# A change to a kernel

A Trainium2 kernel in Tile for eight cores. Each change is traced through the code before it is run; then its result is given, and at the end why.

## The inputs

From the reference program:

~~~python
D_MODEL = 1024
BATCH = 1
SEQ = 256
DEPTH = 2
N_A_LAYERS = DEPTH // 2
N_B_LAYERS = DEPTH - N_A_LAYERS
HEAD_DIM = 64
DIFF_HEADS = D_MODEL // (2 * HEAD_DIM)
MOBA_HEADS = D_MODEL // HEAD_DIM
D_FF = 2816
ROPE_THETA = 10000.0
MOBA_BLOCK = 256
MOBA_TOPK = 3
DIFF_Q_CHUNK = 128
MOBA_Q_CHUNK = 64
FFN_RESIDUAL_SCALE = 0.5
NORM_EPS = 1e-6
kernel_name = "yoco_diffattn_moba_macaron_sandwich"
_drawn_inputs = setup_float32
def setup_float32(seed: int = 0) -> dict:
    key = jax.random.key(0)
    ks = jax.random.split(key, 16)
    f32 = jnp.float32
    nrm = lambda k, shape, s: jax.random.normal(k, shape, f32) * s
    gain = lambda k, shape: 1.0 + 0.05 * jax.random.normal(k, shape, f32)
    return {
        "x": jax.random.normal(ks[0], (BATCH, SEQ, D_MODEL), f32),
        "ffn_norm": gain(ks[1], (DEPTH, 2, 2, D_MODEL)),
        "ffn_w_in": nrm(ks[2], (DEPTH, 2, D_MODEL, 2 * D_FF), D_MODEL ** -0.5),
        "ffn_w_out": nrm(ks[3], (DEPTH, 2, D_FF, D_MODEL), D_FF ** -0.5),
        "mix_norm": gain(ks[4], (DEPTH, 2, D_MODEL)),
        "diff_w_qkv": nrm(ks[5], (N_A_LAYERS, D_MODEL, 3 * D_MODEL), D_MODEL ** -0.5),
        "diff_lambda": nrm(ks[6], (N_A_LAYERS, 4, HEAD_DIM), 0.1),
        "diff_subln": gain(ks[7], (N_A_LAYERS, 2 * HEAD_DIM)),
        "diff_w_o": nrm(ks[8], (N_A_LAYERS, D_MODEL, D_MODEL), D_MODEL ** -0.5),
        "kv_norm": gain(ks[9], (D_MODEL,)),
        "kv_w": nrm(ks[10], (D_MODEL, 2 * D_MODEL), D_MODEL ** -0.5),
        "moba_w_q": nrm(ks[11], (N_B_LAYERS, D_MODEL, D_MODEL), D_MODEL ** -0.5),
        "moba_w_o": nrm(ks[12], (N_B_LAYERS, D_MODEL, D_MODEL), D_MODEL ** -0.5),
    }
def setup_float32(seed=0):
    import zlib
    import numpy as np
    out = dict(_drawn_inputs(seed))
    spreads = {}
    factors = {}
    for name, (base, spread) in spreads.items():
        noise = np.random.default_rng([zlib.crc32(name.encode()), seed]).standard_normal(out[name].shape)
        drawn = base * np.exp(spread * noise) if base else spread * noise
        out[name] = __import__('jax').numpy.asarray(drawn.astype(out[name].dtype))
    for name, factor in factors.items():
        out[name] = (out[name] * factor).astype(out[name].dtype)
    return out
def setup_inputs():
    return {k: jnp.asarray(v).astype(jnp.bfloat16) for k, v in setup_float32(0).items()}
~~~

## The kernel

This version passes the check below. Lines that stand in the diff are not repeated here, as marked.

~~~python
import numpy as np
from contextlib import ExitStack
from concourse import mybir, bass
BF = mybir.dt.bfloat16
F32 = mybir.dt.float32
ALU = mybir.AluOpType
ACT = mybir.ActivationFunctionType
AX = mybir.AxisListType
GROUPS = [list(range(8))]
CORES = ("core_a", "core_b", "hbm")
D = 1024
FF = 352
# ... lines 13 to 18 stand in the diff
        "diff_w_o": (None, CORES, None),
        "moba_w_q": (None, None, CORES),
        "moba_w_o": (None, CORES, None),
    }
def rope_np():
    pos = np.arange(256, dtype=np.float32)
    inv = (1.0 / (10000.0 ** (np.arange(0, 64, 2, dtype=np.float32) / 64))).astype(np.float32)
    ang = pos[:, None] * inv[None, :]
    ang = np.concatenate([ang, ang], -1)
    c, s = np.cos(ang), np.sin(ang)
    s = s.copy()
    s[:, :32] *= -1.0
    t = np.stack([np.stack([c * 0.125, c], 1), np.stack([s * 0.125, s], 1)], 1)
    return np.ascontiguousarray(t.reshape(2, 128, 256).transpose(1, 0, 2).astype(np.float32))
def kernel(tc, ins, outs):
    nc = tc.nc
    v, s, pe, gp = nc.vector, nc.scalar, nc.tensor, nc.gpsimd
    import ml_dtypes
    cst = np.zeros((128, 128 + 256 + 16 + 8), np.float32)
    cst[:, 0:128] = np.eye(128)
    m = np.zeros((128, 256), np.float32)
    i = np.arange(128)
    m[:, 128:] = np.where(i[None, :] <= i[:, None], 0.0, -1e30)
    cst[:, 128:384] = m
    cst[np.arange(128), 384 + np.arange(128) % 16] = 1.0
    cst[:, 400:408] = 1.0
    cst_d = nc.inline_tensor(cst.astype(ml_dtypes.bfloat16), name="cst_tab")
    cf = np.zeros((128, 16 + 128 + 8), np.float32)
    cf[0:16, 0:16] = np.eye(16)
    cf[:, 16:144] = 1.0
    cf[:, 144:147] = np.array([4.0, 2.0, 0.0]) / D
    cf[:, 147:150] = np.array([-0.5, -1.0, 0.0])
    cf_d = nc.inline_tensor(cf, name="cf_tab")
    rope_d = nc.inline_tensor(rope_np(), name="rope_tab")
    with ExitStack() as st:
        W = st.enter_context(tc.sbuf_pool(name="wts", bufs=1))
        K = st.enter_context(tc.sbuf_pool(name="keep", bufs=1))
        T = st.enter_context(tc.sbuf_pool(name="tmp", bufs=2))
# ... lines 57 to 85 stand in the diff
        wqkv = W.tile([128, 8, 3, 128], BF, name="wqkv")
        wo = W.tile([128, D], BF, name="wo")
# ... lines 88 to 127 stand in the diff
        ones = cb[:, 400:401]
        id16 = cfs[0:16, 0:16]
        ones16 = cfs[0:16, 16:144]
        vk = cfs[:, 144:147]
        vp_ = cfs[:, 147:150]
        qz = [[K.tile([128, 2, 128], BF, name=f"qz{a}{g}") for g in range(2)] for a in range(2)]
        kT = K.tile([128, 256], BF, name="kT")
        vv_ = [K.tile([128, 128], BF, name=f"v{g}") for g in range(2)]
        kT2 = K.tile([128, 256], BF, name="kT2")
        vv2 = [K.tile([128, 2, 128], BF, name=f"v2{g}") for g in range(2)]
        for t_ in vv2 + qz[0] + qz[1]:
            gp.memset(t_[:], 0.0)
        def rs3(ss, n, k, name):
            vv = T.tile([n, 2], F32, tag=f"rv{n}", name=name + "v")
            v.scalar_tensor_tensor(out=vv[:, 0:k], in0=ss.to_broadcast([n, k]) if k > 1 else ss, scalar=EPS * D, in1=vk[:n, 0:k], op0=ALU.add, op1=ALU.mult)
            r = T.tile([n, 2], F32, tag=f"rr{n}", name=name + "r")
            gp.tensor_tensor(out=r[:, 0:k], in0=vv[:, 0:k], in1=vp_[:n, 0:k], op=ALU.pow)
            return r
        def rs1(ss, n, scale, name):
            vv = T.tile([n, 1], F32, tag=f"sv{n}", name=name + "v")
            v.tensor_scalar(out=vv[:], in0=ss, scalar1=scale, scalar2=EPS, op0=ALU.mult, op1=ALU.add)
# ... lines 149 to 161 stand in the diff
            ss = T.tile([128, 1], F32, tag="xss", name="xss")
# ... lines 163 to 178 stand in the diff
            s.copy(out=xr[:], in_=tp[:])
            xres[g] = xr
        nlam = K.tile([128, 1], F32, name="nlam")
        def lam():
            lp = K.tile([128, 2, 64], F32, name="lp")
            lv4 = lamv[:].rearrange("p (a b) d -> p a b d", b=2)
            v.tensor_tensor(out=lp[:], in0=lv4[:, :, 0, :], in1=lv4[:, :, 1, :], op=ALU.mult)
            ls = K.tile([128, 2], F32, name="ls")
            v.tensor_reduce(out=ls[:], in_=lp[:], axis=AX.X, op=ALU.add)
# ... lines 188 to 199 stand in the diff
            semi[0] += 1
            inc = cc.remote_dma_broadcast_einops(dst[:], src, remote_sem=sm, **kw)
# ... lines 202 to 278 stand in the diff
                s.copy(out=xs[:, 0:512], in_=tp[:, 0:512])
                v.tensor_copy(xs[:, 512:1024], tp[:, 512:1024])
                bcast(recv_o[g], xs[:], repeat="R p f -> S (R p) f")
                nc.sync.dma_start(out=outs[0][0, g * 128:(g + 1) * 128, :], in_=recv_o[g][:])
# ... lines 283 to 300 stand in the diff
            t2 = T.tile([128, nh, 64], F32, tag=f"t2{nh}", name=name + "2")
            cs, sn = tab
            rc = r[:, 0:1]
            v.scalar_tensor_tensor(out=t1[:], in0=ps, scalar=rc, in1=cs, op0=ALU.mult, op1=ALU.mult)
            for e in range(2):
                o = slice(e * 32, e * 32 + 32)
                i_ = slice(32 - e * 32, 64 - e * 32)
                v.scalar_tensor_tensor(out=t2[:, :, o], in0=ps[:, :, i_], scalar=rc, in1=sn[:, :, o], op0=ALU.mult, op1=ALU.mult)
            v.tensor_tensor(out=out, in0=t1[:], in1=t2[:], op=ALU.add)
        def tab(g, q):
            tb = rope[:, g].rearrange("p (a q d) -> p a q d", a=2, q=2)
# ... lines 312 to 318 stand in the diff
            nm = T.tile([128, 2], F32, tag="nm", name="nm")
            v.tensor_reduce(out=nm[:], in_=sc[:, :, :nk], axis=AX.X, op=ALU.max, negate=True)
            sm = T.tile([128, 2], F32, tag="sm", name="sm")
            pr = T.tile([128, 2, 256], BF, tag="pr", name="pr")
            for h in range(2):
                s.activation(out=pr[:, h, :nk], in_=sc[:, h, :nk], func=ACT.Exp, bias=nm[:, h:h + 1], scale=1.0, accum_out=sm[:, h:h + 1])
            rc = T.tile([128, 2], F32, tag="rc", name="rc")
            v.reciprocal(out=rc[:], in_=sm[:])
            return pr, rc
        def diag(col, name):
            d = T.tile([128, 128], BF, tag="dg", bufs=4, name=name)
            v.tensor_scalar(out=d[:], in0=ident, scalar1=col, scalar2=None, op0=ALU.mult)
            return d
# ... lines 332 to 338 stand in the diff
                    s.activation(out=o, in_=y[:], func=ACT.Copy, scale=1.0 if scale is None else scale)
                elif scale is None:
                    v.tensor_copy(o, y[:])
                else:
                    v.tensor_scalar(out=o, in0=y[:], scalar1=scale, scalar2=None, op0=ALU.mult)
            a2a(recv_a[b][g], ys[:])
        def qz_ev(qT, src):
# ... lines 346 to 352 stand in the diff
            psv = ps[:, 0:256].rearrange("p (h d) -> p h d", d=64)
# ... lines 354 to 425 stand in the diff
            oT = T.tile([128, 128], BF, tag="oT", name="oT2")
            v.tensor_copy(oT[:], op[:])
            yield
            y_out(b, g, oT, wo2, None)
        def post(k, half):
            t = hpost if half else gT
            return t[:, :, k].unsqueeze(2).to_broadcast([128, 8, 16])
        posts = [post(1, True), post(9, False), post(3, True), post(5, True), post(11, False), post(7, True)]
        def main(b, g):
            if b in (0, 2, 3, 5):
                n = {0: 0, 2: 1, 3: 2, 5: 3}[b]
                h = None if b == 0 else recv_h[b - 1][g]
                r = r0[g] if b == 0 else recv_r[b - 1][g]
                yield from ffn(b, n, g, h, r)
            elif b == 1:
                yield from diff(b, g, recv_h[0][g], recv_r[0][g])
# ... lines 442 to 480 stand in the diff
            pass
~~~

## The check

Each version is built for the chip and then run in the instruction-level simulator with its race detector on. The run must end, and the outputs must be finite and agree with the reference within bounds. A version can fail by a data race, a semaphore race, a deadlock, NaN or inf, wrong values, a read of memory that it has not written, or a refusal by the build. The simulator fills memory that was never written with NaN and refuses most reads of bytes that still belong to an earlier tile. Tile gives a tile its slot at its first write; tiles of one tag take their slots in the order in which the code first writes them, while other ready work may be reordered; a deadlock over slots is found when the kernel is built.

## Change 1, to the kernel above

~~~diff
--- before.py
+++ after.py
@@ -13,6 +13,7 @@
 EPS = 1e-6
 LAM_INIT = 0.2
 KS = (128, 128, 96)
+LIM = 3
 def input_shard_spec():
     return {
         "ffn_w_out": (None, None, CORES, None),
@@ -57,29 +58,33 @@
         P = st.enter_context(tc.psum_pool(name="ps", bufs=1))
         def pt(shape, dt, tag, bufs, name):
             return P.tile(shape, dt, tag=tag, bufs=bufs, name=name)
-        def gu(shape, dt, name):
-            return pt(shape, dt, "gu", 4, name)
+        def gu(shape, dt, name, tag="gate"):
+            return pt(shape, dt, tag, 2 if tag in ("y", "st") else 1, name)
         recv_a = [[K.tile([128, D], BF, name=f"ra{b}_{g}") for g in range(2)] for b in range(6)]
         recv_h = [[K.tile([128, 128, 8], BF, name=f"rh{b}_{g}") for g in range(2)] for b in range(5)]
         recv_r = [[K.tile([128, 1 if b in (0, 3) else 2], F32, name=f"rr{b}_{g}") for g in range(2)] for b in range(5)]
         recv_o = [K.tile([128, D], BF, name=f"ro{g}") for g in range(2)]
         allrecv = [t[:] for q in (recv_a, recv_h, recv_r) for r in q for t in r] + [t[:] for t in recv_o]
+        warm = K.tile([128, 256], BF, name="warm")
+        v.memset(warm[:], 0.0)
+        tw = K.tile([128, 1], F32, name="tw")
+        s.activation(out=tw[:], in_=warm[:, 0:1], func=ACT.Tanh)
+        def dummy(n):
+            t = gu([128, 256], F32, "dum", "y")
+            for _ in range(n):
+                pe.matmul(t[:], lhsT=warm[:, 0:128], rhs=warm[:], start=True, stop=True)
         xt = [K.tile([128, D], BF, name=f"xt{g}") for g in range(2)]
         for g in range(2):
             nc.sync.dma_start(out=xt[g][:], in_=ins["x"][0, g * 128:(g + 1) * 128, :])
         cb = K.tile([128, 408], BF, name="cb")
         nc.scalar.dma_start(out=cb[:], in_=cst_d[:, :])
-        gr = K.tile([14, D], BF, name="gr")
-        v.memset(gr[:], 0.0)
-        nc.scalar.dma_start(out=gr[0:8, :], in_=ins["ffn_norm"].rearrange("a b c d -> (a b c) d"))
+        ga = K.tile([8, D], BF, name="ga")
+        nc.scalar.dma_start(out=ga[:], in_=ins["ffn_norm"].rearrange("a b c d -> (a b c) d"))
         pid = nc.partition_id()
         cc = st.enter_context(tc.collective(replica_groups=GROUPS, shared_outs=allrecv, sems=34))
         sems = list(cc.sems)
         cfs = K.tile([128, 152], F32, name="cfs")
         nc.scalar.dma_start(out=cfs[:], in_=cf_d[:, :])
-        nc.scalar.dma_start(out=gr[8:12, :], in_=ins["mix_norm"].rearrange("a b d -> (a b) d"))
-        nc.scalar.dma_start(out=gr[12:13, :], in_=ins["kv_norm"].rearrange("(a d) -> a d", a=1))
-        nc.scalar.dma_start(out=gr[13:14, 0:128], in_=ins["diff_subln"][:, :])
         xo = [K.tile([16, D], BF, name=f"xo{g}") for g in range(2)]
         w_in = [W.tile([128, 8, 2, FF], BF, name=f"w_in{n}") for n in range(4)]
         w_out = [W.tile([128, 3, D], BF, name=f"w_out{n}") for n in range(4)]
@@ -88,40 +93,50 @@
         wkv = W.tile([128, 8, 2, 128], BF, name="wkv")
         wq2 = W.tile([128, 8, 128], BF, name="wq2")
         wo2 = W.tile([128, D], BF, name="wo2")
-        def load_in(n):
+        loads = []
+        def ld(out, in_, lim):
+            i_ = nc.sync.dma_start(out=out, in_=in_)
+            if lim:
+                tc.add_manual_dep(i_.ins, loads[-lim].ins.name, mybir.DependencyInfo(mybir.DependencyClass.Sync, mybir.DependencyReason.DATA))
+            loads.append(i_)
+        def load_in(n, lim, step=1):
             src = ins["ffn_w_in"][n // 2, n % 2].rearrange("(c p) (u f) -> p c u f", p=128, u=2)
-            for c in range(8):
-                nc.sync.dma_start(out=w_in[n][:, c], in_=src[:, c, :, bass.ds(pid * FF, FF)])
-        def load_out(n):
+            for c in range(0, 8, step):
+                ld(w_in[n][:, c:c + step], src[:, c:c + step, :, bass.ds(pid * FF, FF)], lim)
+        def load_out(n, lim):
             src = ins["ffn_w_out"][n // 2, n % 2]
             for k, kk in enumerate(KS):
-                nc.sync.dma_start(out=w_out[n][:kk, k, :], in_=src[k * 128:k * 128 + kk, :])
-        load_in(0)
+                ld(w_out[n][:kk, k, :], src[k * 128:k * 128 + kk, :], lim)
+        def load_qkv(dst, src, nu, lim):
+            src = src.rearrange("(c p) (u f) -> p c u f", p=128, u=nu)
+            for u in range(nu):
+                for h in range(2):
+                    ld(dst[:, h * 4:h * 4 + 4, u, :], src[:, h * 4:h * 4 + 4, u, bass.ds(pid * 128, 128)], lim)
+        load_in(0, 0)
+        load_out(0, 0)
+        gb = K.tile([6, D], BF, name="gb")
+        v.memset(gb[:], 0.0)
         for g in range(2):
             nc.scalar.dma_start(out=xo[g][:], in_=ins["x"][0, bass.ds(pid * 16 + g * 128, 16), :])
+        nc.scalar.dma_start(out=gb[0:4, :], in_=ins["mix_norm"].rearrange("a b d -> (a b) d"))
+        nc.scalar.dma_start(out=gb[4:5, :], in_=ins["kv_norm"].rearrange("(a d) -> a d", a=1))
+        nc.scalar.dma_start(out=gb[5:6, 0:128], in_=ins["diff_subln"][:, :])
         rope = K.tile([128, 2, 256], F32, name="rope")
         nc.scalar.dma_start(out=rope[:], in_=rope_d[:, :, :])
         lamv = K.tile([128, 4, 64], BF, name="lamv")
         nc.scalar.dma_start(out=lamv[:], in_=ins["diff_lambda"][0].rearrange("a d -> (a d)").partition_broadcast(128).rearrange("p (a d) -> p a d", a=4))
-        load_out(0)
-        qsrc = ins["diff_w_qkv"][0].rearrange("(c p) (u f) -> p c u f", p=128, u=3)
-        for u in range(3):
-            for h in range(2):
-                nc.sync.dma_start(out=wqkv[:, h * 4:h * 4 + 4, u, :], in_=qsrc[:, h * 4:h * 4 + 4, u, bass.ds(pid * 128, 128)])
-        nc.sync.dma_start(out=wo[:], in_=ins["diff_w_o"][0])
-        load_in(1)
-        load_out(1)
-        load_in(2)
-        load_out(2)
-        ksrc = ins["kv_w"].rearrange("(c p) (u f) -> p c u f", p=128, u=2)
-        for u in range(2):
-            for h in range(2):
-                nc.sync.dma_start(out=wkv[:, h * 4:h * 4 + 4, u, :], in_=ksrc[:, h * 4:h * 4 + 4, u, bass.ds(pid * 128, 128)])
+        load_qkv(wqkv, ins["diff_w_qkv"][0], 3, LIM)
+        ld(wo[:], ins["diff_w_o"][0], LIM)
+        load_in(1, LIM)
+        load_out(1, LIM)
+        load_in(2, LIM)
+        load_out(2, LIM)
+        load_qkv(wkv, ins["kv_w"], 2, LIM)
         for h in range(2):
-            nc.sync.dma_start(out=wq2[:, h * 4:h * 4 + 4, :], in_=ins["moba_w_q"][0].rearrange("(c p) f -> p c f", p=128)[:, h * 4:h * 4 + 4, :])
-        nc.sync.dma_start(out=wo2[:], in_=ins["moba_w_o"][0])
-        load_in(3)
-        load_out(3)
+            ld(wq2[:, h * 4:h * 4 + 4, :], ins["moba_w_q"][0].rearrange("(c p) f -> p c f", p=128)[:, h * 4:h * 4 + 4, :], LIM)
+        ld(wo2[:], ins["moba_w_o"][0], LIM)
+        load_in(3, LIM)
+        load_out(3, LIM)
         ident = cb[:, 0:128]
         mask = cb[:, 128:384]
         sel = cb[:, 384:400]
@@ -149,13 +164,16 @@
             r = T.tile([n, 1], F32, tag=f"sr{n}", name=name + "r")
             gp.tensor_tensor(out=r[:], in0=vv[:], in1=vp_[:n, 0:1], op=ALU.pow)
             return r
-        gT_ps = pt([128, 8, 16], BF, "r", 2, "gT_ps")
-        for c in range(8):
-            pe.transpose(gT_ps[:, c, 0:14], gr[:, c * 128:(c + 1) * 128], ident[:14, :14])
         gT = K.tile([128, 8, 16], F32, name="gT")
-        v.tensor_copy(gT[:, :, 0:14], gT_ps[:, :, 0:14])
         hpost = K.tile([128, 8, 16], F32, name="hpost")
-        v.tensor_scalar(out=hpost[:, :, 0:14], in0=gT[:, :, 0:14], scalar1=0.5, scalar2=None, op0=ALU.mult)
+        def gains(src, n, off):
+            ps = gu([128, 8, 8], BF, "gT_ps", "st")
+            for c in range(8):
+                pe.transpose(ps[:, c, 0:n], src[:, c * 128:(c + 1) * 128], ident[:n, :n])
+            v.tensor_copy(gT[:, :, off:off + n], ps[:, :, 0:n])
+        def gains2():
+            gains(gb, 6, 8)
+            v.tensor_scalar(out=hpost[:, :, 0:8], in0=gT[:, :, 0:8], scalar1=0.5, scalar2=None, op0=ALU.mult)
         xres = [None, None]
         h0, r0 = [], []
         def start(g):
@@ -163,16 +181,18 @@
             junk = T.tile([128, D], BF, tag="junk", name="junk")
             s.activation(out=junk[:], in_=xt[g][:], func=ACT.Square, accum_out=ss[:])
             h = K.tile([128, 8, 128], BF, name=f"h0_{g}")
-            tp = gu([128, 8, 128], BF, "tp")
+            tp = gu([128, 8, 128], BF, "tp", ("yT", "hp")[g])
             for c in range(8):
                 pe.transpose(tp[:, c, :], xt[g][:, c * 128:(c + 1) * 128], ident)
+            if g == 0:
+                gains(ga, 8, 0)
             for hf in range(2):
                 sl = slice(hf * 4, hf * 4 + 4)
                 v.tensor_tensor(out=h[:, sl], in0=tp[:, sl], in1=gT[:, sl, 0].unsqueeze(2).to_broadcast([128, 4, 128]), op=ALU.mult)
             h0.append(h)
             r0.append(rs3(ss[:], 128, 2, "x0"))
         def own(g):
-            tp = pt([128, 8, 16], BF, "r", 2, "tpo")
+            tp = gu([128, 8, 16], BF, "tpo", "st")
             for c in range(8):
                 pe.transpose(tp[:, c, :], xo[g][:, c * 128:(c + 1) * 128], ident[:16, :16])
             xr = T.tile([128, 8, 16], F32, tag=f"xres{g}", name="xr0")
@@ -188,12 +208,9 @@
             le = K.tile([128, 2], F32, name="le")
             s.activation(out=le[:], in_=ls[:], func=ACT.Exp)
             v.tensor_scalar(out=nlam[:], in0=le[:, 1:2], scalar1=le[:, 0:1], scalar2=-LAM_INIT, op0=ALU.subtract, op1=ALU.add)
-        def fold(wt, k, x=1.0):
-            for c in range(8):
+        def fold(wt, k, cs, x=1.0):
+            for c in cs:
                 v.tensor_scalar(out=wt[:, c], in0=wt[:, c], scalar1=gT[:, c, k:k + 1], scalar2=x, op0=ALU.mult, op1=ALU.mult)
-        def fold_diff():
-            fold(wqkv, 8, 2.0)
-            v.tensor_scalar(out=wo[:], in0=wo[:], scalar1=gT[:, 0, 13:14], scalar2=1.0 - LAM_INIT, op0=ALU.mult, op1=ALU.mult)
         semi = [0]
         def bcast(dst, src, **kw):
             sm = sems[semi[0]]
@@ -202,77 +219,87 @@
             cc.wait_inc(sm, inc, acquire=[dst[:]])
         def a2a(dst, src):
             bcast(dst, src, rearrange="R (S p) f -> S (R p) f")
+        def inproj(n, ts, hvs, u, cs):
+            for c in cs:
+                for t, hv in zip(ts, hvs):
+                    pe.matmul(t[:, :FF], lhsT=hv(c), rhs=w_in[n][:, c, u, :], start=(c == 0), stop=(c == 7))
+        pre0 = {}
+        def first():
+            tags = (("gate", "up"), ("y", "y"))
+            for g in range(2):
+                pre0[g] = [gu([128, 512], F32, "i0", tags[g][u]) for u in range(2)]
+            for c in range(8):
+                for g in range(2):
+                    for u in range(2):
+                        pe.matmul(pre0[g][u][:, :FF], lhsT=h0[g][:, c, :], rhs=w_in[0][:, c, u, :], start=(c == 0), stop=(c == 7))
         def ffn(b, n, g, h, r):
-            def hv(c):
-                return h0[g][:, c, :] if b == 0 else h[:, :, c]
-            gt = gu([128, 512], F32, "gate")
-            up = gu([128, 512], F32, "up")
             if b == 0:
-                for c in range(8):
-                    for u, t in ((0, gt), (1, up)):
-                        pe.matmul(t[:, :FF], lhsT=hv(c), rhs=w_in[n][:, c, u, :], start=(c == 0), stop=(c == 7))
+                gt, up = pre0[g]
             else:
-                for u, t in ((0, gt), (1, up)):
-                    for c in range(8):
-                        pe.matmul(t[:, :FF], lhsT=hv(c), rhs=w_in[n][:, c, u, :], start=(c == 0), stop=(c == 7))
+                gt = gu([128, 512], F32, "gate", "gate")
+                up = gu([128, 512], F32, "up", "up")
+                def mm(t, u, cs):
+                    for c in cs:
+                        pe.matmul(t[:, :FF], lhsT=h[:, :, c], rhs=w_in[n][:, c, u, :], start=(c == 0), stop=(c == 7))
+                mm(gt, 0, range(8))
             th = T.tile([128, FF], F32, tag="th", name="th")
             s.activation(out=th[:], in_=gt[:, :FF], func=ACT.Tanh, scale=r[:, 0:1])
             uu = T.tile([128, FF], F32, tag="uu", name="uu")
             v.scalar_tensor_tensor(out=uu[:], in0=th[:], scalar=1.0, in1=gt[:, :FF], op0=ALU.add, op1=ALU.mult)
+            yield
+            if b:
+                mm(up, 1, range(4))
+            yield
+            if b:
+                mm(up, 1, range(4, 8))
             hid = T.tile([128, FF], BF, tag="hid", name="hid")
-            for lo, hi in ((0, 128), (128, FF)):
-                v.scalar_tensor_tensor(out=hid[:, lo:hi], in0=uu[:, lo:hi], scalar=r[:, 1:2], in1=up[:, lo:hi], op0=ALU.mult, op1=ALU.mult)
-            yield
-            hp = pt([128, 3, 128], BF, "y", 2, "hp")
-            hT = T.tile([128, 3, 128], BF, tag="hT", name="hT")
-            for k, kk in enumerate(KS):
-                pe.transpose(hp[:kk, k, :], hid[:, k * 128:k * 128 + kk], ident)
-                if k == 0:
-                    s.copy(out=hT[:, 0, :], in_=hp[:, 0, :])
-            s.copy(out=hT[:, 1, :], in_=hp[:, 1, :])
-            v.tensor_copy(hT[:96, 2, :], hp[:96, 2, :])
+            v.scalar_tensor_tensor(out=hid[:], in0=uu[:], scalar=r[:, 1:2], in1=up[:, :FF], op0=ALU.mult, op1=ALU.mult)
+            hp = gu([128, 2, 128], BF, "hp", "hp")
+            hp2 = gu([96, 128], BF, "hp2", "st")
+            hT = T.tile([128, 2, 128], BF, tag="hT", name="hT")
+            hT2 = T.tile([96, 128], BF, tag="hT2", name="hT2")
+            for k in range(2):
+                pe.transpose(hp[:, k, :], hid[:, k * 128:k * 128 + 128], ident)
+            pe.transpose(hp2[:], hid[:, 256:352], ident)
+            s.copy(out=hT[:], in_=hp[:])
+            v.tensor_copy(hT2[:], hp2[:])
             yield
             ys = T.tile([128, D], BF, tag="ys", name="ys")
             for j in range(2):
-                y = pt([128, 512], F32, "y", 2, "y")
+                y = gu([128, 512], F32, "y", "y")
                 for k, kk in enumerate(KS):
-                    pe.matmul(y[:], lhsT=hT[:kk, k, :], rhs=w_out[n][:kk, k, j * 512:(j + 1) * 512], start=(k == 0), stop=(k == 2))
+                    pe.matmul(y[:], lhsT=hT[:, k, :] if k < 2 else hT2[:], rhs=w_out[n][:kk, k, j * 512:(j + 1) * 512], start=(k == 0), stop=(k == 2))
                 if j == 0:
                     s.copy(out=ys[:, 0:512], in_=y[:])
+                    yield
                 else:
                     v.tensor_copy(ys[:, 512:1024], y[:])
             a2a(recv_a[b][g], ys[:])
         def chain(b, g, post):
-            cp = pt([128, 512], F32, "r", 2, "cp")
-            yT = cp[:, 0:128].rearrange("p (c t) -> p c t", c=8)
-            ssp = cp[0:16, 128:129]
-            rb = cp[:, 144:160]
-            ss2 = cp[0:16, 176:177]
+            yT = gu([128, 8, 16], F32, "yT", "yT")
             ra = recv_a[b][g]
             for c in range(8):
                 pe.matmul(yT[:, c, :], lhsT=ra[:, c * 128:(c + 1) * 128], rhs=sel, start=True, stop=True)
             sq = T.tile([128, 8, 16], BF, tag="sq", name="sq")
-            s.activation(out=sq[:], in_=yT, func=ACT.Square)
+            s.activation(out=sq[:], in_=yT[:], func=ACT.Square)
             yg = T.tile([128, 8, 16], F32, tag="yg", name="yg")
-            v.tensor_tensor(out=yg[:], in0=yT, in1=post, op=ALU.mult)
-            for c in range(8):
-                pe.matmul(ssp, lhsT=sq[:, c, :], rhs=ones, start=(c == 0), stop=(c == 7))
-            def dummy(n):
-                for _ in range(n):
-                    pe.matmul(cp[:, 256:512], lhsT=ident, rhs=mask, start=True, stop=True)
-            yield
-            r = rs1(ssp, 16, 1.0 / D, "po")
-            dummy(6)
+            v.tensor_tensor(out=yg[:], in0=yT[:], in1=post, op=ALU.mult)
+            yield
+            ssp = gu([16, 1], F32, "ssp", "st")
+            for c in range(8):
+                pe.matmul(ssp[:], lhsT=sq[:, c, :], rhs=ones, start=(c == 0), stop=(c == 7))
+            r = rs1(ssp[:], 16, 1.0 / D, "po")
+            yield
             dg = T.tile([16, 16], F32, tag="dg16", name="dg16")
             v.tensor_scalar(out=dg[:], in0=id16, scalar1=r[:, 0:1], scalar2=None, op0=ALU.mult)
-            pe.matmul(rb, lhsT=ones16, rhs=dg[:], start=True, stop=True)
+            rb = gu([128, 16], F32, "rb", "st")
+            pe.matmul(rb[:], lhsT=ones16, rhs=dg[:], start=True, stop=True)
             t = T.tile([128, 8, 16], F32, tag="ct", name="ct")
-            v.tensor_tensor(out=t[:], in0=yg[:], in1=rb.unsqueeze(1).to_broadcast([128, 8, 16]), op=ALU.mult)
-            dummy(2)
+            v.tensor_tensor(out=t[:], in0=yg[:], in1=rb[:].unsqueeze(1).to_broadcast([128, 8, 16]), op=ALU.mult)
             if b == 5:
                 xf = T.tile([128, 8, 16], BF, tag="xf", name="xf")
                 v.tensor_tensor(out=xf[:], in0=t[:], in1=xres[g][:], op=ALU.add)
-                tp = pt([16, D], BF, "y", 2, "tpf")
+                tp = gu([16, D], BF, "tpf", "y")
                 for c in range(8):
                     pe.transpose(tp[:, c * 128:(c + 1) * 128], xf[:, c, :], ident)
                 xs = T.tile([16, D], BF, tag="xs", name="xs")
@@ -283,18 +310,18 @@
                 return
             hb = T.tile([128, 16, 8], BF, tag="hb", name="hb")
             v.tensor_tensor(out=hb[:].rearrange("p t c -> p c t"), in0=t[:], in1=xres[g][:], op=ALU.add)
-            bcast(recv_h[b][g], hb[:].rearrange("p t c -> p (t c)"), repeat="R p (t c) -> S p (R t) c", c=8) if False else bcast(
-                recv_h[b][g][:].rearrange("p (r t) c -> p r (t c)", r=8), hb[:].rearrange("p t c -> p (t c)"), repeat="R p f -> S p R f")
+            bcast(recv_h[b][g][:].rearrange("p (r t) c -> p r (t c)", r=8), hb[:].rearrange("p t c -> p (t c)"), repeat="R p f -> S p R f")
             yield
             sq2 = T.tile([128, 16, 8], BF, tag="sq2", name="sq2")
             s.activation(out=sq2[:], in_=hb[:], func=ACT.Square)
             xn = T.tile([128, 8, 16], F32, tag=f"xres{g}", name="xn")
             v.tensor_tensor(out=xn[:], in0=t[:], in1=xres[g][:], op=ALU.add)
             xres[g] = xn
-            for c in range(8):
-                pe.matmul(ss2, lhsT=sq2[:, :, c], rhs=ones, start=(c == 0), stop=(c == 7))
+            ss2 = gu([16, 1], F32, "ss2", "st")
+            for c in range(8):
+                pe.matmul(ss2[:], lhsT=sq2[:, :, c], rhs=ones, start=(c == 0), stop=(c == 7))
             k = 1 if b in (0, 3) else 2
-            r3 = rs3(ss2, 16, k, "pr")
+            r3 = rs3(ss2[:], 16, k, "pr")
             bcast(recv_r[b][g], r3[:, 0:k], repeat="R p f -> S (R p) f")
         def rope_ev(ps, tab, nh, r, out, name):
             t1 = T.tile([128, nh, 64], F32, tag=f"t1{nh}", name=name + "1")
@@ -312,7 +339,7 @@
             return [tb[:, a, q, :].unsqueeze(1).to_broadcast([128, 2, 64]) for a in range(2)]
         def softmax(g, qT, kT):
             nk = 128 * (g + 1)
-            sc = gu([128, 2, 256], F32, "sc")
+            sc = gu([128, 2, 256], F32, "sc", "gate")
             for h in range(2):
                 pe.matmul(sc[:, h, :nk], lhsT=ident, rhs=mask[:, 256 - nk:256], start=True, stop=False)
                 pe.matmul(sc[:, h, :nk], lhsT=qT[:, h, :], rhs=kT[:, :nk], start=False, stop=True)
@@ -332,7 +359,7 @@
         def y_out(b, g, oT, wt, scale):
             ys = T.tile([128, D], BF, tag="ys", name="ysa")
             for j in range(2):
-                y = pt([128, 512], F32, "y", 2, "ya")
+                y = gu([128, 512], F32, "ya", "y")
                 pe.matmul(y[:], lhsT=oT[:], rhs=wt[:, j * 512:(j + 1) * 512], start=True, stop=True)
                 o = ys[:, j * 512:(j + 1) * 512]
                 if j == 0:
@@ -346,7 +373,7 @@
             s.copy(out=qT[0:64, 0, :], in_=src[0:64])
             v.tensor_copy(qT[64:128, 1, :], src[64:128])
         def diff(b, g, h, r):
-            ps = gu([128, 384], F32, "qkv")
+            ps = gu([128, 384], F32, "qkv", "gate")
             for c in range(8):
                 pe.matmul(ps[:], lhsT=h[:, :, c], rhs=wqkv[:, c].rearrange("p u f -> p (u f)"), start=(c == 0), stop=(c == 7))
             qk = T.tile([128, 4, 64], BF, tag="qk", name="qk")
@@ -354,72 +381,78 @@
             for q in (1, 0):
                 rope_ev(psv[:, 2 * q:2 * q + 2], tab(g, q), 2, r, qk[:, 2 * q:2 * q + 2, :], f"rd{q}")
             s.activation(out=vv_[g][:], in_=ps[:, 256:384], func=ACT.Copy, scale=r[:, 0:1])
-            yield
-            tq = gu([128, 2, 128], BF, "tq")
+            dummy(4)
+            yield
+            tk = gu([128, 128], BF, "tk", "hp")
+            tq = gu([128, 128], BF, "tq", "up")
             qkf = qk[:].rearrange("p h d -> p (h d)")
-            for q in (1, 0):
-                pe.transpose(tq[:, q, :], qkf[:, q * 128:(q + 1) * 128], ident)
+            pe.transpose(tk[:], qkf[:, 128:256], ident)
+            pe.transpose(tq[:], qkf[:, 0:128], ident)
             qT = qz[0][g]
-            s.copy(out=kT[:, g * 128:(g + 1) * 128], in_=tq[:, 1, :])
-            qz_ev(qT, tq[:, 0, :])
+            s.copy(out=kT[:, g * 128:(g + 1) * 128], in_=tk[:])
+            qz_ev(qT, tq)
             yield
             pr, rc = softmax(g, qT, kT)
             rl = T.tile([128, 1], F32, tag="rl", name="rl")
             v.tensor_tensor(out=rl[:], in0=rc[:, 1:2], in1=nlam[:], op=ALU.mult)
             d1 = diag(rc[:, 0:1], "d1")
             d2 = diag(rl[:, 0:1], "d2")
-            yield
-            at_ps = gu([128, 2, 128], F32, "atp")
+            dummy(4)
+            yield
+            at_ps = gu([128, 2, 128], F32, "atp", "hp")
             for kb in range(g + 1):
                 pe.matmul(at_ps[:, kb, :], lhsT=pr[:, 0, kb * 128:(kb + 1) * 128], rhs=d1[:], start=True, stop=False)
                 pe.matmul(at_ps[:, kb, :], lhsT=pr[:, 1, kb * 128:(kb + 1) * 128], rhs=d2[:], start=False, stop=True)
             at = T.tile([128, 2, 128], BF, tag="at", name="at")
             s.copy(out=at[:, :g + 1], in_=at_ps[:, :g + 1])
-            op = gu([128, 256], F32, "op")
+            op = gu([128, 128], F32, "op", "up")
             for kb in range(g + 1):
-                pe.matmul(op[:, 0:128], lhsT=vv_[kb][:], rhs=at[:, kb, :], start=(kb == 0), stop=(kb == g))
+                pe.matmul(op[:], lhsT=vv_[kb][:], rhs=at[:, kb, :], start=(kb == 0), stop=(kb == g))
             osq = T.tile([128, 128], BF, tag="osq", name="osq")
-            s.activation(out=osq[:], in_=op[:, 0:128], func=ACT.Square)
+            s.activation(out=osq[:], in_=op[:], func=ACT.Square)
             oT = T.tile([128, 128], BF, tag="oT", name="oT")
-            v.tensor_copy(oT[:], op[:, 0:128])
-            pe.matmul(op[:, 128:129], lhsT=osq[:], rhs=ones, start=True, stop=True)
-            rs = rs1(op[:, 128:129], 128, 1.0 / 128, "su")
+            v.tensor_copy(oT[:], op[:])
+            oss = gu([128, 1], F32, "oss", "gate")
+            pe.matmul(oss[:], lhsT=osq[:], rhs=ones, start=True, stop=True)
+            rs = rs1(oss[:], 128, 1.0 / 128, "su")
             yield
             y_out(b, g, oT, wo, rs[:, 0:1])
         def kvproj(g, h, r):
-            ps = gu([128, 256], F32, "kps")
+            ps = gu([128, 256], F32, "kps", "hp")
             for c in range(8):
                 pe.matmul(ps[:], lhsT=h[:, :, c], rhs=wkv[:, c].rearrange("p u f -> p (u f)"), start=(c == 0), stop=(c == 7))
             kk = T.tile([128, 2, 64], BF, tag="kk", name="kk")
             rope_ev(ps[:, 0:128].rearrange("p (h d) -> p h d", d=64), tab(g, 1), 2, r, kk[:], "rk")
             for hh in range(2):
                 s.activation(out=vv2[g][:, hh, hh * 64:hh * 64 + 64], in_=ps[:, 128 + hh * 64:192 + hh * 64], func=ACT.Copy, scale=r[:, 0:1])
-            tq = gu([128, 128], BF, "tk")
+            tq = gu([128, 128], BF, "tk2", "hp")
             pe.transpose(tq[:], kk[:].rearrange("p h d -> p (h d)"), ident)
             s.copy(out=kT2[:, g * 128:(g + 1) * 128], in_=tq[:])
         def moba(b, g, h, r):
-            ps = gu([128, 128], F32, "qps")
+            ps = gu([128, 128], F32, "qps", "gate")
             for c in range(8):
                 pe.matmul(ps[:], lhsT=h[:, :, c], rhs=wq2[:, c, :], start=(c == 0), stop=(c == 7))
             qk = T.tile([128, 2, 64], BF, tag="kk", name="qq")
             rope_ev(ps[:].rearrange("p (h d) -> p h d", d=64), tab(g, 0), 2, r, qk[:], "rq")
-            yield
-            tq = gu([128, 128], BF, "tq2")
+            dummy(6)
+            yield
+            tq = gu([128, 128], BF, "tq2", "up")
             pe.transpose(tq[:], qk[:].rearrange("p h d -> p (h d)"), ident)
             qT = qz[1][g]
             qz_ev(qT, tq)
             yield
             pr, rc = softmax(g, qT, kT2)
             dg = [diag(rc[:, hh:hh + 1], f"dd{hh}") for hh in range(2)]
-            yield
-            at_ps = gu([128, 2, 2, 128], F32, "atp2")
+            dummy(4)
+            yield
+            at_ps = gu([128, 2, 2, 128], F32, "atp2", "hp")
             for hh in range(2):
                 for kb in range(g + 1):
                     pe.matmul(at_ps[:, hh, kb, :], lhsT=pr[:, hh, kb * 128:(kb + 1) * 128], rhs=dg[hh][:], start=True, stop=True)
             at = T.tile([128, 2, 2, 128], BF, tag="at2", name="at2")
             s.copy(out=at[:, 0, :g + 1], in_=at_ps[:, 0, :g + 1])
             v.tensor_copy(at[:, 1, :g + 1], at_ps[:, 1, :g + 1])
-            op = gu([128, 128], F32, "op2")
+            op = gu([128, 128], F32, "op2", "up")
             for hh in range(2):
                 for kb in range(g + 1):
                     pe.matmul(op[:], lhsT=vv2[kb][:, hh, :], rhs=at[:, hh, kb, :], start=(hh == 0 and kb == 0), stop=(hh == 1 and kb == g))
@@ -442,39 +475,43 @@
             else:
                 yield from moba(b, g, recv_h[3][g], recv_r[3][g])
         def after(b, g):
-            if b == 0 and g == 0:
-                own(0)
-                own(1)
-                lam()
-                fold_diff()
-            elif b == 0 and g == 1:
-                fold(w_in[1].rearrange("p c u f -> p c (u f)"), 2)
-            elif b == 1 and g == 0:
-                pass
-            elif b == 1 and g == 1:
-                fold(w_in[2].rearrange("p c u f -> p c (u f)"), 4)
-                fold(wkv.rearrange("p c u f -> p c (u f)"), 12, 2.0)
-            elif b == 2 and g == 1:
-                fold(wq2, 10, 2.0)
-            elif b == 3 and g == 0:
-                fold(w_in[3].rearrange("p c u f -> p c (u f)"), 6)
-            if b == 3:
+            cs = range(4 * g, 4 * g + 4)
+            if b == 0:
+                if g == 0:
+                    own(0)
+                    own(1)
+                    gains2()
+                fold(wqkv, 8, cs, 2.0)
+                if g == 1:
+                    lam()
+                    v.tensor_scalar(out=wo[:], in0=wo[:], scalar1=gT[:, 0, 13:14], scalar2=1.0 - LAM_INIT, op0=ALU.mult, op1=ALU.mult)
+            elif b == 1:
+                fold(w_in[1].rearrange("p c u f -> p c (u f)"), 2, cs)
+            elif b == 2:
+                fold(w_in[2].rearrange("p c u f -> p c (u f)"), 4, cs)
+                fold(wkv.rearrange("p c u f -> p c (u f)"), 12, cs, 2.0)
+            elif b == 3:
                 kvproj(g, recv_h[2][g], recv_r[2][g])
+                fold(wq2, 10, cs, 2.0)
+            elif b == 4:
+                fold(w_in[3].rearrange("p c u f -> p c (u f)"), 6, cs)
         E = mybir.EngineType
         st.enter_context(tc.manual_schedule(engines={E.PE, E.DVE, E.Activation, E.Pool}))
+        dummy(16)
         for g in range(2):
             start(g)
-        prev = None
+        first()
+        FFN_ORD = "mcmcmcmcm"
+        ATT_ORD = "mccmcmcmm"
+        prev = iter(())
         for b in range(6):
             for g in range(2):
-                m = main(b, g)
-                parts = [m, prev] if prev is not None else [m]
-                while parts:
-                    for q in list(parts):
-                        try:
-                            next(q)
-                        except StopIteration:
-                            parts.remove(q)
+                gens = {"m": main(b, g), "c": prev}
+                for q in FFN_ORD if b in (0, 2, 3, 5) else ATT_ORD:
+                    next(gens[q], None)
+                for q in "cm":
+                    for _ in gens[q]:
+                        pass
                 after(b, g)
                 prev = chain(b, g, posts[b])
         for _ in prev:
~~~

### Trace

1. Hunks in order.
 - `LIM = 3`.
 - `gu` now takes a tag: bufs 2 for `y` and `st`, 1 for `gate`, `up`, `hp`, `yT`.
 - New `warm`, `tw`, and `dummy` (tag `y`).
 - `gr` is split into `ga` (8 rows) and `gb` (6 rows).
 - Loads go through `ld`, with manual deps `lim` back.
 - `gains` and `gains2` fill `gT` and `hpost` (tag `st`).
 - `start` uses tags `yT`/`hp`; `own` uses `st`.
 - `fold` takes a range.
 - New `first()` with `pre0` (`gate`, `up`, `y`, `y`).
 - `ffn` is recut with more yields; `hp2`/`hT2` are split off.
 - `chain` uses `yT`, `st`, `y`.
 - Attention tiles are retagged.
 - `after` spreads the folds over g; the order strings drive the interleave.

2. PSUM space. `gate` 1 + `up` 1 + `hp` 1 + `yT` 1 + `y` 2 + `st` 2 = 8 banks. The largest tiles, such as [128, 512] F32 and [128, 8, 128] BF, are 2 KiB per partition. The Trainium skill's PSUM page gives 8 banks of 2 KiB per partition. It fits exactly.

3. Loads. `loads[-lim].ins.name` is read before the append. The first limited load comes after 8 + 3 = 11 unlimited ones, so index -3 exists, and every edge points to an earlier DMA on the same queue. No cycle arises. Each weight region is still loaded once: `w_in` in 8 chunks with step 1, `w_out` in 3, qkv in 6, kv in 4, wq2 in 2.

4. Gains. Does any reader touch an unwritten `gT` column? `gains(ga, 8, 0)` writes columns 0–7 inside `start(0)`, ahead of the `gT[:, sl, 0]` read. `gains(gb, 6, 8)` writes 8–13 in `after(0, 0)`, with rows 8–11 mix_norm, 12 kv_norm and 13 subln. `posts` uses `hpost` 1, 3, 5, 7 and `gT` 9, 11. The first chain runs after `after(0, 0)`, so `hpost` is filled. The subln row's tail is covered by `v.memset(gb[:], 0.0)`.

5. Start of the manual order. `dummy(16)` takes one `y` slot; nothing reads it, so it is free once its matmuls end. `start(0)` holds `yT` and `start(1)` holds `hp`, both read by the DVE within `start`. `gains` takes an `st` slot and copies it out.

6. `first()`. `tags = (("gate", "up"), ("y", "y"))`. So `pre0[0]` is one `gate` and one `up` tile, and `pre0[1]` is two tiles of tag `y`. All four are open at once because the c loop writes each of them from c = 0 to c = 7. After `first()`, both `y` slots belong to `pre0[1]`. Who reads `pre0[1]` last? Only `gt, up = pre0[g]` in `ffn` with b = 0, g = 1: the ACT Tanh and DVE `uu` read its first tile, and the DVE `hid` reads its second.

7. The driver at b = 0, g = 0: `gens = {"m": main(0, 0), "c": iter(())}`, order `"mcmcmcmcm"`.
 - m1: Tanh and `uu` on `pre0[0]`.
 - m2: nothing.
 - m3: `hid`, transposes into `hp` and `hp2`, copies.
 - m4: `y = gu([128, 512], F32, "y", "y")`, the matmuls, then `s.copy(out=ys[:, 0:512], in_=y[:])`.
 - m5: the second `y`, then `v.tensor_copy` and `a2a`.

 `main(0, 1)` is created only in the next trip of `for g in range(2)`.

8. Can the `y` of m4 get a slot? The first writes of tag `y` so far are the dummy, `pre0[1][0]`, `pre0[1][1]`, then this `y`. With bufs 2 the fourth must wait until one of the `pre0[1]` tiles is released. The earlier release is `pre0[1][0]`, after the Tanh (ACT) and `uu` (DVE) of `main(0, 1)`. The other needs `hid` of `main(0, 1)`.

9. Does anything let those reads go first? `tc.manual_schedule(engines={E.PE, E.DVE, E.Activation, E.Pool})` was entered before `start`, and its name and the hand-written orders say that these engines keep the code's order. On ACT, the `s.copy` of m4 then stands before the Tanh of `main(0, 1)`. The circle is: ACT copy waits for the PE matmul into `y`; that matmul waits for the release of `pre0[1][0]`; the release waits for the Tanh; the Tanh is behind the copy on ACT. The other slot closes likewise: `hid` of g = 1 is behind the g = 0 `v.tensor_copy(ys[:, 512:1024], y[:])` on the DVE and needs `uu`, which needs the same Tanh. Without strict order the Tanh would have its inputs (`r0[1]`, `pre0[1][0]`) ready and could run early; the body of `manual_schedule` is not printed, and that is the only way out.

10. Remaining tags.
 - `gate` in `diff`: `ps` is fully read by `rope_ev` and the `vv_` activation before `sc`; `sc` is read before `oss`.
 - `hp` in `diff`: `tk` is copied before `atp`. In `kvproj`, `kps` is read before `tk2`.
 - `up`: `tq` is evacuated before `op`.
 - `st`: `ssp`, `rb`, `ss2`, `hp2` are each read in the same segment in which they are written, so interleaving leaves none open across another's turn.
 - `tpf` (tag `y`) is copied in its own segment.

 These all close.

11. Data order. wqkv halves fold in `after(0, 0)` and `after(0, 1)`, before `main(1, 0)`. `w_in[1]` folds at b = 1 for use at b = 2; `w_in[2]` and `wkv` at b = 2; `wq2` at b = 3; `w_in[3]` at b = 4 for b = 5. `hT2` is [96, 128] against `w_out[n][:96, 2]`, so contraction sizes match. `chain(b, 0)` runs during `main(b, 1)`, so `recv_h[b][0]` precedes `main(b + 1, 0)`. `r0` uses two slots of `rr128` and no third [128, 2] tile of that tag is made.

12. Weighing. The one fault is the `y` tag: two slots pinned by `pre0[1]` while `main(0, 0)` needs a third ahead of the reads that would free them. Under the manual order it is certain and comes in the first block, and a wait for a slot that never frees should be found when the kernel is built. The forecast is a deadlock; the remaining doubt is whether the unprinted scheduler would move the g = 1 Tanh ahead.

Verdict before the run: it deadlocks (chance of passing: 6 in 100).

### Result

The version deadlocked.

~~~text
concourse.bass_interp.DeadlockException: Deadlock detected!
Tile y_386 (needed by I-387, InstMatmult from kernel.py::271) is waiting for a slot of tag 'y' (without tag= or offset=, a tile's tag is its name) of pool 'ps' (bufs=2); all of that tag's slots are held by i0_336, i0_337.
If the tiles on a line above must be live at the same time, raise bufs= for their tag or give some of them another tag.
Core 0, ins I-388, InstMatmult from kernel.py::271 deadlocked waiting for instruction I-387, InstMatmult from kernel.py::271 to start in instruction I-388
Core 0, ins I-389, InstMatmult from kernel.py::271 deadlocked waiting for instruction I-388, InstMatmult from kernel.py::271 to start in instruction I-389
Core 0, ins I-390, InstTensorCopy from kernel.py::273 deadlocked waiting for instruction I-389, InstMatmult from kernel.py::271 to complete in instruction I-390
Core 0, ins I-395, InstTensorCopy from kernel.py::276 deadlocked waiting for instruction I-394, InstMatmult from kernels/t
~~~

## Trying a fix

Steps 6 to 9 found this. The message's `i0_336` and `i0_337` are the two `pre0[1]` tiles that fill tag `y`, and `y_386`, first written by I-387, is the first output tile of `main(0, 0)`. This repair leaves one `y` slot free before `main(0, 1)`.

~~~diff
--- before.py
+++ after.py
@@ -226,5 +226,5 @@
         pre0 = {}
         def first():
-            tags = (("gate", "up"), ("y", "y"))
+            tags = (("gate", "up"), ("yT", "y"))
             for g in range(2):
                 pre0[g] = [gu([128, 512], F32, "i0", tags[g][u]) for u in range(2)]
~~~

Both `y` tiles of `main(0, 0)` now share the free slot, each copied out in turn. `pre0[1][0]` takes `yT` after `start(0)` has read it; Tanh and `uu` of `main(0, 1)` free it before `chain(0, 0)` writes `yT`. `pre0[1][1]` leaves `y` at `hid`. Eight banks remain, and each tile still fits one. The main risk is a later fault that this early deadlock hid. Chance of passing: 87 in 100.

The patched version passed the check.

The run confirms that the deadlock over tag `y` is gone and that no second fault lay behind it for this check; the patched version was not run on a chip. The patch cures the fault for the check; it changes one tag in `first()` and keeps its matmuls and both order strings. It gives up an overlap: the two output tiles of `main(0, 0)` now pass through one `y` slot, so the second tile's matmuls wait for the first copy.

## Why change 1 failed

The rule, stated by the message, is that a tile of tag `y` waits while all `bufs=2` slots are held. The deadlock comes from the written order: the reads that would free a slot stand after the copies of the two output tiles of `main(0, 0)`, the first on ACT and the second on the DVE.

In the kernel before the change, each g allocated its own gate and up under `gu` with four slots and read them in the same generator; `y` was a separate tag.

On a chip. The build stops while the instructions are being ordered, so no program exists and nothing reaches a chip.

The trace in hindsight. Steps 6 to 9 decided it, and they hold. Recounted: 8 banks, 11 unlimited loads before the first limited one, and the first output `y` as the fourth first write of its tag, after the dummy and the two `pre0[1]` tiles.

Step 9 rested on the name `manual_schedule`, whose body is not printed; the deadlock settles that the g = 1 Tanh was not moved ahead. Steps 3, 4, 10 and 11 found no fault in the loads, the gains, the other tags or the data order. The patched version keeps those lines and passes, which agrees with them.

To carry over. When a change opens accumulators for several groups at once under a tag that later tiles share, count the slots held. Then check that a slot is left for the next tile of that tag, or that a holder's last read is written before that tile, in the order the manual schedule keeps.
